# A change to a kernel

A Trainium2 kernel in Tile for eight cores. Each change is traced through the code before it is run; then its result is given, and at the end why.

## The inputs

From the reference program:

~~~python
D_MODEL = 1024
BATCH = 1
SEQ = 1024
DEPTH = 2
GRID_W = 64
EPS = 1e-6
ROPE_THETA = 10000.0
Q_BLOCK = 128
MLA_HEADS = 6
MLA_NOPE = 64
MLA_ROPE = 32
MLA_V = 64
MLA_QK = MLA_NOPE + MLA_ROPE
Q_LORA = 256
KV_LORA = 128
MLA_WIDTH = MLA_HEADS * MLA_V
NA_HEADS = 6
NA_DIM = 64
NA_WIDTH = NA_HEADS * NA_DIM
NA_KR_MAX = 8
NA_KC = 16
DIFF_HEADS = 4
DIFF_QK = 32
DIFF_V = 2 * DIFF_QK
DIFF_WIDTH = DIFF_HEADS * DIFF_V
MIX_WIDTH = MLA_WIDTH + NA_WIDTH + DIFF_WIDTH
IN_SIZES = (Q_LORA, KV_LORA, MLA_ROPE, 3 * NA_WIDTH, 3 * DIFF_WIDTH, MLA_WIDTH, NA_WIDTH, DIFF_WIDTH)
N_IN = sum(IN_SIZES)
IN_SPLITS = tuple(sum(IN_SIZES[:i + 1]) for i in range(len(IN_SIZES) - 1))
kernel_name = "hybrid_mla_natten_diff_encoder"
_drawn_inputs = setup_float32
def setup_float32(seed: int = 0) -> dict:
    key = jax.random.key(0)
    ks = jax.random.split(key, 24)
    f32 = jnp.float32
    L = DEPTH
    def nrm(k, shape, s):
        return jax.random.normal(k, shape, f32) * s
    def gain(k, shape):
        return 1.0 + 0.05 * jax.random.normal(k, shape, f32)
    return {
        "x": jax.random.normal(ks[0], (BATCH, SEQ, D_MODEL), f32),
        "c": jax.random.normal(ks[1], (BATCH, D_MODEL), f32),
        "ada_w": nrm(ks[2], (L, D_MODEL, 3 * D_MODEL), 0.5 * D_MODEL ** -0.5),
        "ada_b": nrm(ks[3], (L, 3 * D_MODEL), 0.02),
        "norm_g": gain(ks[4], (L, D_MODEL)),
        "w_in": nrm(ks[5], (L, D_MODEL, N_IN), D_MODEL ** -0.5),
        "q_lat_g": gain(ks[6], (L, Q_LORA)),
        "w_uq": nrm(ks[7], (L, Q_LORA, MLA_HEADS * MLA_QK), Q_LORA ** -0.5),
        "kv_lat_g": gain(ks[8], (L, KV_LORA)),
        "w_ukv": nrm(ks[9], (L, KV_LORA, MLA_HEADS * (MLA_NOPE + MLA_V)), KV_LORA ** -0.5),
        "mla_q_g": gain(ks[10], (L, MLA_QK)),
        "mla_k_g": gain(ks[11], (L, MLA_QK)),
        "na_q_g": gain(ks[12], (L, NA_DIM)),
        "na_k_g": gain(ks[13], (L, NA_DIM)),
        "na_rpb": nrm(ks[14], (L, NA_HEADS, 2 * NA_KR_MAX - 1, 2 * NA_KC - 1), 0.1),
        "diff_q_g": gain(ks[15], (L, DIFF_QK)),
        "diff_k_g": gain(ks[16], (L, DIFF_QK)),
        "lam_q1": nrm(ks[17], (L, DIFF_QK), 0.1),
        "lam_k1": nrm(ks[18], (L, DIFF_QK), 0.1),
        "lam_q2": nrm(ks[19], (L, DIFF_QK), 0.1),
        "lam_k2": nrm(ks[20], (L, DIFF_QK), 0.1),
        "subln_g": gain(ks[21], (L, DIFF_V)),
        "w_out": nrm(ks[22], (L, MIX_WIDTH, D_MODEL), MIX_WIDTH ** -0.5),
    }
def setup_float32(seed=0):
    import zlib
    import numpy as np
    out = dict(_drawn_inputs(seed))
    spreads = {}
    factors = {'ada_b': 4.734,
     'norm_g': 7.898,
     'q_lat_g': 8.0,
     'w_uq': 4.107,
     'kv_lat_g': 8.0,
     'mla_q_g': 8.0,
     'mla_k_g': 8.0,
     'na_q_g': 8.0,
     'na_k_g': 8.0,
     'na_rpb': 8.0,
     'diff_q_g': 8.0,
     'diff_k_g': 8.0,
     'lam_q1': 8.0,
     'lam_k1': 8.0,
     'lam_q2': 8.0,
     'lam_k2': 8.0,
     'subln_g': 8.0}
    for name, (base, spread) in spreads.items():
        noise = np.random.default_rng([zlib.crc32(name.encode()), seed]).standard_normal(out[name].shape)
        drawn = base * np.exp(spread * noise) if base else spread * noise
        out[name] = __import__('jax').numpy.asarray(drawn.astype(out[name].dtype))
    for name, factor in factors.items():
        out[name] = (out[name] * factor).astype(out[name].dtype)
    return out
def setup_inputs():
    return {k: jnp.asarray(v).astype(jnp.bfloat16) for k, v in setup_float32(0).items()}
~~~

## The kernel

This version passes the check below. Parts that the changes do not touch are left out, as marked.

~~~python
import math
import ml_dtypes
import numpy as np
import concourse.bass as bass
from concourse import mybir
from concourse.expressions import smax, smin
F32 = mybir.dt.float32
F16 = mybir.dt.float16
BF = mybir.dt.bfloat16
AF = mybir.ActivationFunctionType
ALU = mybir.AluOpType
AX = mybir.AxisListType
ET = mybir.EngineType
EPS = 1e-6
GROUP = [list(range(8))]
def input_shard_spec():
    a = ("core_a", "core_b", "hbm")
    return {"x": (None, a, None), "ada_w": (None, None, a), "ada_b": (None, a)}
def _mask_table():
    m = np.full((8, 128, 5, 128), -1e30, np.float32)
    p = np.arange(128)
    for c in range(8):
# ... lines 23 to 52 left out
def kernel(tc, ins, outs):
    nc = tc.nc
    out = outs[0]
    V, A, G, PE, SP = nc.vector, nc.scalar, nc.gpsimd, nc.tensor, nc.sync
# ... lines 57 to 65 left out
    rp_d = [nc.dram_tensor(f"rpad{l}", [94, 127], BF) for l in range(2)]
    scr_d = nc.dram_tensor("scratch", [4, 8], F16)
    gn_d = nc.dram_tensor("gath_na", [8, 128, 1158], F16)
# ... lines 69 to 74 left out
    with st:
        cp = st.enter_context(tc.tile_pool(name="const", bufs=1))
        wk = st.enter_context(tc.tile_pool(name="work", bufs=1))
        gp = st.enter_context(tc.tile_pool(name="gath", bufs=1))
        ps = st.enter_context(tc.psum_pool(name="ps", bufs=1))
        st.enter_context(tc.manual_schedule(engines={ET.SP, ET.PE}))
        def pS(shape=(128, 512), dt=F32, name="pS"):
            return ps.tile(list(shape), dt, name=name, tag="s", bufs=3)
        def pT(shape=(128, 512), dt=F32, name="pT"):
            return ps.tile(list(shape), dt, name=name, tag="t", bufs=3)
        def small(shape, dt=F32, name="sm"):
            return ps.tile(list(shape), dt, name=name, tag="sm", bufs=2)
        def tl(shape, dt=F32, name="t", tag=None, bufs=1):
            return wk.tile(list(shape), dt, name=name, tag=tag or name, bufs=bufs)
        def bc(ap, shape):
            return ap.broadcast_to(list(shape))
        mt = cp.tile([128, 8, 98], F16, name="mt")
        V.memset(mt[:], 0.0)
        mTn = [cp.tile([128, 128], F16, name=f"mTn{i}") for i in range(3)]
        for t in mTn:
            V.memset(t[:], 0.0)
        gd = gp.tile([128, 8, 1284], F16, name="gd")
        gm = gp.tile([128, 8, 1926], F16, name="gm")
        sd = gp.tile([128, 1284], F16, name="sd")
        sm_ = gp.tile([128, 1926], F16, name="sm_")
        sn = gp.tile([128, 1158], F16, name="sn")
# ... lines 101 to 105 left out
        for v_ in (sd_v, sm_v, sn_v):
            V.memset(v_[:, :, 64:65], 1.0)
        vrow = cp.tile([22, 128], BF, name="vrow")
        A.dma_start(vrow[0:8, :], ins["c"][0].rearrange("(k p) -> k p", p=128))
        identb = cp.tile([128, 128], BF, name="identb")
        SP.dma_start(identb[:], identb_d[:, :])
        A.dma_start(vrow[8:14, :], ins["ada_b"].rearrange("l (k p) -> (l k) p", p=128))
        x_tok = cp.tile([128, 1024], BF, name="x_tok")
        SP.dma_start(x_tok[:], ins["x"][0])
        A.dma_start(vrow[14:22, :], ins["norm_g"][0].rearrange("(k p) -> k p", p=128))
        def load_ada(l):
            t = tl([128, 8, 384], BF, name=f"ada{l}", tag="wD" if l == 0 else "wA")
            SP.dma_start(t[:], ins["ada_w"][l].rearrange("(k p) n -> p k n", p=128))
            return t
        ada = {0: load_ada(0)}
        sel = cp.tile([6, 384], F16, name="sel")
        SP.dma_start(sel[:], sel_d[:, :])
        ident16 = cp.tile([128, 128], F16, name="ident16")
        SP.dma_start(ident16[:], ident16_d[:, :])
        ident32 = cp.tile([128, 128], F32, name="ident32")
        SP.dma_start(ident32[:], ident_d[:, :])
        WG = {"A": (1824, 2336), "B": (0, 416), "C": (800, 1568), "D": (416, 800), "E": (1568, 1824), "F": (2336, 3360)}
        def load_w(l, g):
            a, b = WG[g]
            t = tl([128, 8, b - a], BF, name=f"w{g}{l}", tag=f"w{g}")
            src = ins["w_in"][l].rearrange("(k p) n -> p k n", p=128)[:, :, a:b]
            if b - a > 512:
                m = (b - a) // 2
                SP.dma_start(t[:, :, 0:m], src[:, :, 0:m])
                SP.dma_start(t[:, :, m:], src[:, :, m:])
            else:
                SP.dma_start(t[:], src)
            return t
        def load_wout(l):
            t = tl([128, 8, 1024], BF, name=f"wout{l}", tag="wF")
            src = ins["w_out"][l].rearrange("(k p) n -> p k n", p=128)
            SP.dma_start(t[:, 4:8], src[:, 4:8])
            SP.dma_start(t[:, 0:4], src[:, 0:4])
            return t
        def load_lat(l):
            ukv = tl([128, 768], BF, name=f"ukv{l}", tag="ukv")
            SP.dma_start(ukv[:], ins["w_ukv"][l])
            uq = tl([128, 2, 576], BF, name=f"uq{l}", tag="uq")
            SP.dma_start(uq[:], ins["w_uq"][l].rearrange("(k p) n -> p k n", p=128))
            return uq, ukv
# ... lines 151 to 153 left out
        rope = cp.tile([128, 64], F32, name="rope")
        G.dma_start(rope[:], rope_d[bass.ds(pid * 128, 128), :])
        for nm in ("diff_k_g", "mla_k_g", "diff_q_g", "mla_q_g", "na_k_g", "na_q_g"):
            n = ins[nm].shape[-1]
            G.dma_start(grow[0:1, :, go[nm]:go[nm] + n], ins[nm].rearrange("(a l) n -> a l n", a=1))
        W = {0: {}, 1: {}}
        ng = {}
        W[0]["A"] = load_w(0, "A")
        W[0]["E"] = load_w(0, "E")
        onesb = cp.tile([1, 128], BF, name="onesb")
        V.memset(onesb[:], 1.0)
        eps = cp.tile([128, 1], F32, name="eps")
        V.memset(eps[:], EPS)
        sixty = cp.tile([128, 1], F32, name="sixty")
# ... lines 168 to 170 left out
        vec = cp.tile([128, 22], F32, name="vec")
        V.tensor_copy(vec[:], pv_[:])
        sc = cp.tile([128, 8], F32, name="sc")
        sc2 = cp.tile([128, 8, 2], F16, name="sc2")
        A.activation(sc[:], vec[:, 0:8], AF.Exp, scale=-1.0)
        V.tensor_scalar(sc[:], sc[:], 1e30, 1.0, ALU.min, ALU.add)
        V.reciprocal(sc[:], sc[:])
        V.tensor_tensor(sc[:], sc[:], vec[:, 0:8], ALU.mult)
        V.tensor_copy(sc2[:, :, 0], sc[:])
        V.tensor_tensor(sc2[:, :, 1], sc[:], sc2[:, :, 0], ALU.subtract)
        modg = {}
        def mod_vec(l):
            pm = small([128, 3, 2], name="pmod")
            for q in range(3):
                for k in range(8):
                    PE.matmul(pm[:, q, :], ada[l][:, k, q * 128:(q + 1) * 128], sc2[:, k, :], start=(k == 0), stop=(k == 7))
            mc = tl([128, 3], name="mc")
            V.tensor_tensor(mc[:], pm[:, :, 0], vec[:, 8 + 3 * l:11 + 3 * l], ALU.add)
            V.tensor_tensor(mc[:], mc[:], pm[:, :, 1], ALU.add)
            m2 = tl([128, 3, 2], F16, name="m2")
            V.tensor_copy(m2[:, :, 0], mc[:])
            V.tensor_tensor(m2[:, :, 1], mc[:], m2[:, :, 0], ALU.subtract)
            pmt = small([6, 128], F16, name="pmodT")
            PE.transpose(pmt[:], m2[:].rearrange("p q t -> p (q t)"), ident16[:])
            modr = tl([6, 128], F16, name="modr")
            V.tensor_copy(modr[:], pmt[:])
            return modr
        def mod_send(l, modr):
            modg[l] = tl([6, 8, 128], F16, name=f"modg{l}", tag="modg")
            with tc.collective(replica_groups=GROUP, shared_outs=[modg[l][:]], sems=1) as c_:
                inc = c_.remote_dma_broadcast_einops(modg[l][:], modr[:], remote_sem=c_.sems[0], repeat="R p f -> S p R f")
                c_.wait_inc(c_.sems[0], inc, acquire=[modg[l][:]])
        def mod_bc(dst, l, which, half):
            for i in range(4):
                r_, q = divmod(8 * which + 4 * half + i, 3)
                PE.matmul(dst[:, i * 128:(i + 1) * 128], sel[:, q * 128:(q + 1) * 128], modg[l][:, r_, :], start=True, stop=True)
        def rstd(ss, name, bias=None):
            n = ss.shape[-1]
            r = tl([128, n], name=name, tag="rs", bufs=6)
            A.activation(r[:], ss, AF.Ln, bias=eps[:] if bias is None else bias)
            A.activation(r[:], r[:], AF.Exp, scale=-0.5)
            return r
        def w4(name):
            return tl([128, 1024], name=name, tag="w4", bufs=2)
        junk = tl([128, 1024], BF, name="junk", tag="hlT")
# ... lines 216 to 228 left out
        gb, RT, neglam = {}, {}, {}
        lam_init = [0.8 - 0.6 * math.exp(-0.3 * l) for l in range(2)]
        def gains(l):
            g_ = cp.tile([128, 576], BF, name=f"gb{l}")
            pg = small([128, 512], name="pg")
            PE.matmul(pg[:, 0:384], onesb[:], grow[0:1, l, 0:384], start=True, stop=True)
            (V.tensor_copy if l == 0 else A.copy)(g_[:, 0:384], pg[:, 0:384])
            gb[l] = g_
            RT[l] = {}
        def table(l, nm, eng):
            o = {"dk": 352, "dq": 320, "mk": 160, "mq": 64}[nm]
            g_ = gb[l]
            c_ = cp.tile([128, 64], F32, name=f"rt_{nm}{l}")
            eng.tensor_tensor(c_[:, 0:32], g_[:, o:o + 32], rope[:, 0:32], ALU.mult)
            eng.tensor_tensor(c_[:, 32:48], g_[:, o + 16:o + 32], rope[:, 32:48], ALU.mult)
            eng.tensor_tensor(c_[:, 48:64], g_[:, o:o + 16], rope[:, 48:64], ALU.mult)
            RT[l][nm] = c_
        def lam(l):
            g_ = gb[l]
            pg = small([128, 512], name="pg")
            PE.matmul(pg[:, 0:192], onesb[:], grow[0:1, l, 384:576], start=True, stop=True)
            sub = cp.tile([128, 64], F32, name=f"sub{l}")
            A.activation(sub[:], pg[:, 0:64], AF.Copy, scale=1.0 - lam_init[l])
            A.copy(g_[:, 448:576], pg[:, 64:192])
            gb[l, "sub"] = sub
            lv = cp.tile([128, 64], F32, name=f"lv{l}")
            ls = cp.tile([128, 2], F32, name=f"ls{l}")
            G.tensor_tensor(lv[:, 0:32], g_[:, 448:480], g_[:, 480:512], ALU.mult)
            G.tensor_tensor(lv[:, 32:64], g_[:, 512:544], g_[:, 544:576], ALU.mult)
            V.tensor_reduce(ls[:], lv[:].rearrange("p (a n) -> p a n", a=2), AX.X, ALU.add)
            A.activation(ls[:], ls[:], AF.Exp)
            nl = cp.tile([128, 1], F32, name=f"nl{l}")
            V.tensor_tensor(nl[:], ls[:, 1:2], ls[:, 0:1], ALU.subtract)
            V.tensor_scalar(nl[:], nl[:], -lam_init[l], None, ALU.add)
            neglam[l] = nl
        mod_send(0, mod_vec(0))
        SP.dma_start(scr_d[0:1, 0:1], modg[0][0:1, 0, 0:1])
        gains(0)
        table(0, "dk", V)
        table(0, "mk", G)
        table(0, "dq", G)
        table(0, "mq", G)
        rt_ = {}
        for l in range(2):
            rt_[l] = cp.tile([94, 31], BF, name=f"rpt{l}")
# ... lines 274 to 276 left out
        latg = cp.tile([128, 2, 384], BF, name="latg")
        def load_latg(l):
            SP.dma_start(latg[:, l, 256:384], ins["kv_lat_g"][l:l + 1, :].broadcast_to([128, 128]))
            SP.dma_start(latg[:, l, 0:256], ins["q_lat_g"][l:l + 1, :].broadcast_to([128, 256]))
# ... lines 281 to 283 left out
        mask = cp.tile([128, 640], BF, name="mask")
        G.dma_start(mask[:], mask_d[bass.ds(pid, 1), :, :].rearrange("a p n -> (a p) n"))
        for nm in ("subln_g", "lam_q1", "lam_k1", "lam_q2", "lam_k2"):
            n = ins[nm].shape[-1]
            G.dma_start(grow[0:1, :, go[nm]:go[nm] + n], ins[nm].rearrange("(a l) n -> a l n", a=1))
        flip = cp.tile([128, 128], BF, name="flip")
        SP.dma_start(flip[:], flip_d[:, :])
        seln = cp.tile([128, 256], F16, name="seln")
        SP.dma_start(seln[:], seln_d[:, 0:256])
        def bias_rows(l):
            rp_ = tl([94, 127], BF, name=f"rpp{l}")
            G.memset(rp_[:], 0.0)
            G.tensor_scalar(rp_[:, 48:79], rt_[l][:, ::-1], 8.0, 0.0, ALU.mult, ALU.add)
            SP.dma_start(rp_d[l][:, :], rp_[:])
        BT = {}
        def load_bt(l, ja, jb):
            if ja == 0:
                BT[l] = tl([128, 5, 6, 128], BF, name=f"bt{l}", tag="bt")
            bt = BT[l]
            for j in range(ja, jb):
                for kr in range(2):
                    for qr in range(2):
                        base = rp_d[l][bass.ds(dr0 + (2 * j + kr - qr), 1), :]
                        src = bass.AP(base.tensor, base.offset, [[1, 64], [15 * 127, 6], [1, 64]])
                        SP.dma_start(bt[kr * 64:(kr + 1) * 64, j, :, qr * 64:(qr + 1) * 64], src)
        def mask_bt(l):
            for j in range(5):
                G.tensor_tensor(BT[l][:, j, :, :], BT[l][:, j, :, :],
                                bc(mask[:, j * 128:(j + 1) * 128].unsqueeze(1), [128, 6, 128]), ALU.add)
        def hT_pair(l):
            hhT = tl([128, 1024], F16, name=f"hhT{l}", tag="hhT")
            hlT = tl([128, 1024], F16, name=f"hlT{l}", tag="hlT") if l == 0 else None
            return hhT, hlT
        for l in range(2):
            bias_rows(l)
        pmc = small([128, 24], name="pmc")
        for r_ in range(8):
            PE.matmul(pmc[:, 3 * r_:3 * r_ + 3], modg[0][:, r_, :], sel[:, ::128], start=True, stop=True)
# ... lines 322 to 336 left out
        def layer(l, hT):
# ... lines 338 to 340 left out
            g_ = gb[l]
            def proj(dst, wt, a, b, lo):
                lo = lo if two else 0
                for k in range(8):
                    PE.matmul(dst, hh[:, k * 128:(k + 1) * 128], wt[:, k, a:b], start=(k == 0), stop=(k == 7 and not lo))
                if lo:
                    for k in range(8):
                        PE.matmul(dst[:, 0:lo], hl[:, k * 128:(k + 1) * 128], wt[:, k, a:a + lo], start=False, stop=(k == 7))
            def sums(srcs, H, d, n, name):
                sq = tl([128, H, d], name="sq" + name, tag="sq")
                o = 0
                for s_ in srcs:
                    k = s_.shape[1]
                    A.activation(sq[:, o:o + k], s_, AF.Square, scale=n ** -0.5)
                    o += k
                ss = tl([128, H], name="ss" + name, tag="ss", bufs=4)
                V.tensor_reduce(ss[:], sq[:], AX.X, ALU.add)
                return ss
            def rope_raw(dst, src, tab, H, name, eng=V):
                u = tl([128, H, 32], name="ru" + name, tag="ru", bufs=2)
                v4 = src.rearrange("p h (a e) -> p h a e", a=2)
                eng.tensor_tensor(u[:].rearrange("p h (a e) -> p h a e", a=2), v4[:, :, ::-1, :],
                                bc(tab[:, 32:64].rearrange("p (a e) -> p a e", a=2).unsqueeze(1), [128, H, 2, 16]), ALU.mult)
                eng.tensor_tensor(dst, src, bc(tab[:, 0:32].unsqueeze(1), [128, H, 32]), ALU.mult)
                eng.tensor_tensor(dst, dst, u[:], ALU.add)
            def scaled(r, rs, H, d, hi, lo, eng):
                rb = bc(rs[:].unsqueeze(2), [128, H, d])
                if not two:
                    eng.tensor_tensor(hi, r, rb, ALU.mult)
                    return
                t = tl([128, H, d], name="tsc", tag="tsc", bufs=2)
                eng.tensor_tensor(t[:], r, rb, ALU.mult)
                A.copy(hi, t[:])
                eng.tensor_tensor(lo, t[:], hi, ALU.subtract)
            def transposes(dst, src_of, n, rows, eng):
                pt = small([128, 1024], F16, name="ptr")
                for i in range(n):
                    PE.transpose(pt[0:rows, i * 128:(i + 1) * 128], src_of(i), ident16[:])
                eng(dst, pt[0:rows, 0:n * 128])
# ... lines 380 to 398 left out
            def send_d():
                if two:
                    transposes(sd[0:96, 0:1024], lambda i: kst[:, i, :], 8, 96, V.tensor_copy)
                    cc.remote_dma_broadcast_einops(gd[:], sd[:], remote_sem=cc.sems[0], repeat="R p f -> S p R f")
                    return
                pt = small([128, 1024], F16, name="ptr")
                for b in range(3):
                    n = 96 if b < 2 else 64
                    PE.transpose(pt[0:n, b * 128:(b + 1) * 128], kst[:, 3 * b:3 * b + n // 32, :].rearrange("p u d -> p (u d)"), ident16[:])
                V.tensor_copy(sd[0:96, 640:896], pt[0:96, 0:256])
                V.tensor_copy(sd[0:64, 896:1024], pt[0:64, 256:384])
                cc.remote_dma_broadcast_einops(gd[:, :, 640:1284], sd[:, 640:1284], remote_sem=cc.sems[0], repeat="R p f -> S p R f")
# ... lines 411 to 430 left out
            def t_lat():
                if two:
                    transposes(lT[:], lambda i: lat2[:, i // 3, (i % 3) * 128:(i % 3 + 1) * 128], 6, 128, V.tensor_copy)
                else:
                    transposes(lT[:, 0:384], lambda i: lat[:, i * 128:(i + 1) * 128], 3, 128, V.tensor_copy)
            def na_head(p_, o, name, hi, lo, eng):
                src = p_[:, 0:384].rearrange("p (h e) -> p h e", e=64)
                ss = sums([src], 6, 64, 64, name)
                r = tl([128, 6, 64], name="r" + name, tag="r", bufs=2)
                V.tensor_tensor(r[:], src, bc(g_[:, o:o + 64].unsqueeze(1), [128, 6, 64]), ALU.mult)
                rs = rstd(ss[:], "rs" + name)
                scaled(r[:], rs, 6, 64, hi, lo, eng)
            mxs, out_d = {}, []
            def S(kind, u):
                if kind not in mxs:
                    mxs[kind] = tl([128, 8, 2], name="mx" + kind, tag="mx", bufs=3)
                mx = mxs[kind]
                def na(i, j0, j1):
                    n = (j1 - j0) * 128
                    s_ = pS(name="sn")
                    qq = q1T[:, u, :] if two else q1T[0:96, u, :]
                    kk = kna[:, j0:j1, u * 128:(u + 1) * 128] if two else kna[0:96, j0:j1, u * 128:(u + 1) * 128]
                    PE.matmul(s_[:, 0:n], qq, kk, start=True, stop=False)
                    for j in range(j0, j1):
                        PE.matmul(s_[:, (j - j0) * 128:(j - j0 + 1) * 128], BT[l][:, j, u, :], flip[:], start=False, stop=(j == j1 - 1))
                    V.tensor_reduce(mx[:, u, i:i + 1], s_[:, 0:n], AX.X, ALU.max)
# ... lines 457 to 471 left out
                return [lambda: full(0), lambda: full(1)]
            def mrows(kind, u0, n, slot):
                mx = mxs[kind]
                mm = tl([128, 4], name="mm", bufs=2)
# ... lines 476 to 483 left out
                def rows():
                    pt = pS([128, 512], F16, name="ptm")
                    if kind == "n" and two:
                        PE.transpose(pt[0:4, 0:128], mna[:].rearrange("p h t -> p (h t)"), ident16[:])
                        A.copy(mTn[u0 // 2][0:4, :], pt[0:4, 0:128])
                        return
                    for i in range(n):
                        PE.transpose(pt[0:98, i * 128:(i + 1) * 128], mt[:, slot + i, :], ident16[:])
                    dst = {"d": qdT, "n": q1T, "m": qlT if two else qhT}[kind]
                    A.copy(dst[96:98, u0:u0 + n, :], pt[96:98, 0:n * 128].rearrange("p (u t) -> p u t", t=128))
                return rows
            def P_of(pt_, n, scale):
                P = tl([128, 512], F16, name="P", tag="P", bufs=4)
                A.activation(P[:, 0:n], pt_[:, 0:n], AF.Exp, scale=scale)
                return P
            def ST(kind, u, pv):
                def na(j0, j1):
                    n = (j1 - j0) * 128
                    s_ = pT(name="stn")
                    PE.matmul(s_[:, 0:n], flip[:], BT[l][:, j0:j1, u, :], start=True, stop=False)
                    if two:
                        sl = seln[:, (u % 2) * 128:(u % 2 + 1) * 128]
                        PE.matmul(s_[:, 0:n], sl, bc(mTn[u // 2][:].unsqueeze(1), [128, j1 - j0, 128]), start=False, stop=False)
                    for j in range(j0, j1):
                        d = s_[:, (j - j0) * 128:(j - j0 + 1) * 128]
                        if two:
                            PE.matmul(d, kna[:, j, u * 128:(u + 1) * 128], q1T[:, u, :], start=False, stop=False)
                            PE.matmul(d, kna[:, j, u * 128:(u + 1) * 128], q2T[:, u, :], start=False, stop=(j == j1 - 1))
                        else:
                            PE.matmul(d, kna[0:98, j, u * 128:(u + 1) * 128], q1T[0:98, u, :], start=False, stop=(j == j1 - 1))
                    P = P_of(s_, n, 0.125)
                    def values():
                        for j in range(j0, j1):
                            PE.matmul(pv, P[:, (j - j0) * 128:(j - j0 + 1) * 128], kna[:, j, 768 + u * 65:833 + u * 65], start=(j == 0), stop=(j == 4))
                    return values
                def full(a):
                    s_ = pT(name="st" + kind)
                    for i in range(4):
                        j = a * 4 + i
                        d = s_[:, i * 128:(i + 1) * 128]
                        if kind == "d":
                            c0 = u * 128 if two else 640 + (u // 3) * 128
                            PE.matmul(d, gd[0:98, j, c0:c0 + 128], qdT[0:98, u, :], start=True, stop=True)
                        elif two:
                            c0 = u * 128
                            PE.matmul(d, gm[0:96, j, c0:c0 + 128], qhT[0:96, u, :], start=True, stop=False)
                            PE.matmul(d, gm[0:96, j, 768 + c0:896 + c0], qhT[0:96, u, :], start=False, stop=False)
                            PE.matmul(d, gm[0:98, j, c0:c0 + 128], qlT[0:98, u, :], start=False, stop=True)
                        else:
                            c0 = 768 + u * 128
                            PE.matmul(d, gm[0:98, j, c0:c0 + 128], qhT[0:98, u, :], start=True, stop=True)
                    P = P_of(s_, 512, (32 if kind == "d" else 96) ** -0.5)
                    def values():
                        for i in range(4):
                            j = a * 4 + i
                            v_ = gd[:, j, 1024 + (u // 2) * 65:1089 + (u // 2) * 65] if kind == "d" else gm[:, j, 1536 + u * 65:1601 + u * 65]
                            PE.matmul(pv, P[:, i * 128:(i + 1) * 128], v_, start=(j == 0), stop=(j == 7))
                    return values
                if kind == "n":
                    return [lambda: na(0, 3), lambda: na(3, 5)]
                return [lambda: full(0), lambda: full(1)]
            def out_T(k0, n, eng):
                pt = pS([128, 512], F16, name="pto")
                for i in range(n):
                    PE.transpose(pt[:, i * 128:(i + 1) * 128], ocat[:, (k0 + i) * 128:(k0 + i + 1) * 128], ident16[:])
                eng(oT[:, k0 * 128:(k0 + n) * 128], pt[:, 0:n * 128])
            def evac(pv, n, name):
                o = tl([128, n, 65], name="ev" + name, tag="ev", bufs=2)
                A.copy(o[:], pv[:])
                rl = tl([128, 4], name="rl", bufs=2)
                V.reciprocal(rl[:, 0:n], o[:, :, 64])
                return o, rl
            def fin_d(pv, hp):
                o, rl = evac(pv, 4, "d")
                rn = tl([128, 2], name="rn", bufs=2)
                V.tensor_scalar(rn[:], rl[:, 1::2], neglam[l][:], None, ALU.mult)
                G.tensor_tensor(o[:, 0::2, 0:64], o[:, 0::2, 0:64], bc(rl[:, 0::2].unsqueeze(2), [128, 2, 64]), ALU.mult)
                G.tensor_tensor(o[:, 1::2, 0:64], o[:, 1::2, 0:64], bc(rn[:].unsqueeze(2), [128, 2, 64]), ALU.mult)
                G.tensor_tensor(o[:, 0::2, 0:64], o[:, 0::2, 0:64], o[:, 1::2, 0:64], ALU.add)
                G.tensor_tensor(o[:, 1::2, 0:64], o[:, 0::2, 0:64], o[:, 0::2, 0:64], ALU.mult)
                sso = tl([128, 2], name="sso", bufs=2)
                V.tensor_reduce(sso[:], o[:, 1::2, 0:64], AX.X, ALU.add)
                rs = tl([128, 2], name="rsod", tag="rs", bufs=6)
                A.activation(rs[:], sso[:], AF.Ln, bias=eps[:], scale=1.0 / 64)
                A.activation(rs[:], rs[:], AF.Exp, scale=-0.5)
                G.tensor_tensor(o[:, 0::2, 0:64], o[:, 0::2, 0:64], bc(rs[:].unsqueeze(2), [128, 2, 64]), ALU.mult)
                c_ = slice(768 + 2 * hp * 64, 896 + 2 * hp * 64)
                G.tensor_tensor(ocat[:, c_].rearrange("p (h e) -> p h e", e=64), o[:, 0::2, 0:64],
                                sg[:, c_].rearrange("p (h e) -> p h e", e=64), ALU.mult)
                out_d.append(lambda: out_T(6 + hp, 1, A.copy))
            def fin_h(pv, u0, n, o, tail):
                c_ = slice(o + u0 * 64, o + (u0 + n) * 64)
                dst, gate = (t[:, c_].rearrange("p (h e) -> p h e", e=64) for t in (ocat, sg))
                if tail:
                    rl = tl([128, 4], name="rl", bufs=2)
                    V.reciprocal(rl[:, 0:n], pv[:, :, 64])
                    for i in range(n):
                        V.scalar_tensor_tensor(dst[:, i], pv[:, i, 0:64], rl[:, i:i + 1], gate[:, i], ALU.mult, ALU.mult)
                    return
                e, rl = evac(pv, n, "h")
                G.tensor_tensor(e[:, :, 0:64], e[:, :, 0:64], bc(rl[:, 0:n].unsqueeze(2), [128, n, 64]), ALU.mult)
                G.tensor_tensor(dst, e[:, :, 0:64], gate, ALU.mult)
            groups = [("d", 0, 4), ("d", 4, 4), ("m", 0, 3), ("m", 3, 3), ("n", 0, 3), ("n", 3, 3)]
            py = []
            def py_part(a, ks, first=False, last=False):
                if first:
                    py.append(pS(name=f"py{a}"))
                for k in ks:
                    PE.matmul(py[a][:], oT[:, k * 128:(k + 1) * 128], wo[:, k, a * 512:(a + 1) * 512],
                              start=(first and k == ks[0]), stop=(last and k == ks[-1]))
            s_seq = []
            slot = 0
            for kind, n in (("d", 8), ("m", 6), ("n", 6)):
                for u in range(n):
                    c_ = S(kind, u)
                    s_seq += [(c_[0], None), (c_[1], (kind, u - 1, 2, slot) if u % 2 else None)]
                    slot = (slot + u % 2 * 2) % 8
            late = []
            def s_step():
                for e in late:
                    e[0] -= 1
                while late and late[0][0] <= 0:
                    late.pop(0)[1]()
                if s_seq:
                    f, g = s_seq.pop(0)
                    f()
                    if g:
                        late.append([4, mrows(*g)])
            def steps(n):
                for _ in range(n):
                    s_step()
# ... lines 615 to 628 left out
            def send_n():
                if two:
                    transposes(sn[:, 0:768], lambda i: nk[:, i, :], 6, 128, A.copy)
                else:
                    G.tensor_scalar(sn[64:128, 0:768], w["ukv"][64:128, :], 0.0, 64.0, ALU.mult, ALU.add)
                    transposes(sn[0:64, 0:768], lambda i: nk[:, i, 0:64], 6, 64, A.copy)
                cc.remote_dma_broadcast_einops(gn_d[:, :, :], sn[:], remote_sem=cc.sems[2], repeat="R p f -> S R p f")
# ... lines 636 to 654 left out
            def send_m():
                if two:
                    transposes(sm_[0:96, 0:768], lambda i: kh[:, i, :], 6, 96, A.copy)
                    transposes(sm_[0:96, 768:1536], lambda i: kl[:, i, :], 6, 96, V.tensor_copy)
                    cc.remote_dma_broadcast_einops(gm[:], sm_[:], remote_sem=cc.sems[1], repeat="R p f -> S p R f")
                else:
                    transposes(sm_[0:96, 768:1536], lambda i: kh[:, i, :], 6, 96, V.tensor_copy)
                    cc.remote_dma_broadcast_einops(gm[:, :, 768:1926], sm_[:, 768:1926], remote_sem=cc.sems[1], repeat="R p f -> S p R f")
# ... lines 663 to 684 left out
            def t_dq():
                transposes(qdT[0:96].rearrange("p u t -> p (u t)"), lambda i: qst[:, i, :], 8, 96, A.copy)
# ... lines 687 to 725 left out
            def t_mq():
                transposes(qhT[0:96].rearrange("p u t -> p (u t)"), lambda i: qh[:, i, :], 6, 96, A.copy)
                if two:
                    transposes(qlT[0:96].rearrange("p u t -> p (u t)"), lambda i: ql[:, i, :], 6, 96, A.copy)
# ... lines 730 to 742 left out
            def t_nq():
                if two:
                    transposes(q1T[:].rearrange("p u t -> p (u t)"), lambda i: q1[:, i, :], 6, 128, A.copy)
                    transposes(q2T[:].rearrange("p u t -> p (u t)"), lambda i: q2[:, i, :], 6, 128, V.tensor_copy)
                else:
                    transposes(q1T[0:96].rearrange("p u t -> p (u t)"), lambda i: q1[:, i, 0:96], 6, 96, A.copy)
            if two:
                lam(0)
            gs, gt = w4("gs"), w4("gt")
            sg = tl([128, 1024], F16, name="sg")
            def gate_half(a):
                s_ = slice(a * 512, (a + 1) * 512)
                pg = (pS, pT)[a](name="pgate")
                proj(pg[:], w["F"], a * 512, (a + 1) * 512, 0)
                A.activation(gs[:, s_], pg[:], AF.Relu, bias=sixty[:])
                A.activation(gt[:, s_], gs[:, s_], AF.Exp, scale=-1.0, bias=sixty[:])
                A.activation(gt[:, s_], gt[:, s_], AF.Ln, bias=1.0)
                A.activation(gt[:, s_], gt[:, s_], AF.Exp, scale=-1.0)
            def gate_fin():
                V.scalar_tensor_tensor(sg[:, 0:768], gs[:, 0:768], -60.0, gt[:, 0:768], ALU.add, ALU.mult)
                d_ = slice(768, 1024)
                V.scalar_tensor_tensor(gt[:, d_], gs[:, d_], -60.0, gt[:, d_], ALU.add, ALU.mult)
                G.tensor_tensor(sg[:, d_].rearrange("p (h e) -> p h e", e=64), gt[:, d_].rearrange("p (h e) -> p h e", e=64),
                                bc(gb[l, "sub"][:].unsqueeze(1), [128, 4, 64]), ALU.mult)
# ... lines 767 to 778 left out
            gate_fin()
            t_nq()
            wo = load_wout(l)
            def next_mod():
                mod_send(1, mod_vec(1))
                SP.dma_start(scr_d[2:3, 0:1], modg[1][0:1, 7, 0:1])
                load_latg(1)
                ng[1] = tl([128, 1024], BF, name="ng1", tag="ng")
                SP.dma_start(ng[1][:], ins["norm_g"][1:2, :].broadcast_to([128, 1024]))
                for g in "AB":
                    W[1][g] = load_w(1, g)
                W[1]["uq"], W[1]["ukv"] = load_lat(1)
                W[1]["E"] = load_w(1, "E")
                W[1]["D"] = load_w(1, "D")
                gains(1)
                for nm in ("dk", "dq", "mk", "mq"):
                    table(1, nm, G)
                lam(1)
                return
            def mod_rows():
                AB = w4("A2"), w4("B2")
                for a in range(2):
                    s_ = slice(a * 512, (a + 1) * 512)
                    psc, psh = pS(name="psc"), pS(name="psh")
                    mod_bc(psc, 1, 1, a)
                    mod_bc(psh, 1, 0, a)
                    V.scalar_tensor_tensor(AB[0][:, s_], psc[:], 1.0, ng[1][:, s_], ALU.add, ALU.mult)
                    A.copy(AB[1][:, s_], psh[:])
                return AB
            mask_bt(l)
            ocat = tl([128, 1024], F16, name="ocat", tag="hk")
            oT = tl([128, 1024], F16, name="oT", tag="hlT")
            pend = []
            def flush(keep=0):
                while len(pend) > keep:
                    pend.pop(0)()
            def values_then(v_, kind, u, u0, n, pv):
                def g():
                    v_()
                    if u < u0 + n - 1:
                        return
                    if kind == "d":
                        fin_d(pv, u0 // 4)
                    else:
                        fin_h(pv, u0, n, 384 if kind == "n" else 0, kind == "n" and u0 == 3)
                return g
            fill = []
            while len(s_seq) > 31:
                s_step()
            for gi, (kind, u0, n) in enumerate(groups):
                if gi == 2 and two:
                    next_mod()
                if gi == 3:
                    fill.append(out_d[0])
                if gi == 4:
                    fill.append(out_d[1])
                if gi == 5:
                    while s_seq or late:
                        s_step()
                    AB = mod_rows() if two else None
                    fill += [lambda: out_T(0, 3, A.copy), lambda: py_part(0, (6, 7, 0), first=True), lambda: py_part(0, (1, 2)),
                             lambda: py_part(1, (6, 7, 0), first=True), lambda: py_part(1, (1, 2))]
                pv = small([128, n, 65], name="pv" + kind)
                for u in range(u0, u0 + n):
                    c_ = ST(kind, u, pv[:, u - u0, :])
                    pend.append(c_[0]())
                    flush(2)
                    s_step()
                    if fill:
                        fill.pop(0)()
                    pend.append(values_then(c_[1](), kind, u, u0, n, pv))
                    flush(2)
                    s_step()
            flush()
            while fill:
                fill.pop(0)()
            out_T(3, 3, V.tensor_copy)
            if two:
                W[1]["C"] = load_w(1, "C")
            for a in range(2):
                py_part(a, (3, 4, 5), last=True)
            if two:
                W[1]["F"] = load_w(1, "F")
                load_bt(1, 0, 5)
            return py, gbc, AB
        py, gbc, (A2, B2) = layer(0, hT0)
# ... lines 865 to 887 left out
        py, gbc, _ = layer(1, hT1)
# ... lines 889 to 895 left out
        with tc.collective(replica_groups=GROUP, shared_outs=[gm[:]], sems=1) as c_:
            inc = c_.remote_dma_broadcast_einops(fin, xo[:], remote_sem=c_.sems[0], repeat="R p f -> S p R f")
            c_.wait_inc(c_.sems[0], inc, acquire=[gm[:]])
        SP.dma_start(out[0].rearrange("(r p) f -> p r f", r=8), fin)
~~~

## The check

Each version is built for the chip and then run in the instruction-level simulator with its race detector on. The run must end, and the outputs must be finite and agree with the reference within bounds. A version can fail by a data race, a semaphore race, a deadlock, NaN or inf, wrong values, a read of memory that it has not written, or a refusal by the build. The simulator fills memory that was never written with NaN and refuses most reads of bytes that still belong to an earlier tile. Tile gives a tile its slot at its first write; tiles of one tag take their slots in the order in which the code first writes them, while other ready work may be reordered; a deadlock over slots is found when the kernel is built.

## Change 1, to the kernel above

~~~diff
--- before.py
+++ after.py
@@ -179,21 +179,25 @@
         V.tensor_copy(sc2[:, :, 0], sc[:])
         V.tensor_tensor(sc2[:, :, 1], sc[:], sc2[:, :, 0], ALU.subtract)
         modg = {}
-        def mod_vec(l):
-            pm = small([128, 3, 2], name="pmod")
+        def mod_vec(l, run):
+            pm = small([128, 3, 2], name="pmod") if l == 0 else pS([128, 3, 2], name="pmod")
             for q in range(3):
                 for k in range(8):
                     PE.matmul(pm[:, q, :], ada[l][:, k, q * 128:(q + 1) * 128], sc2[:, k, :], start=(k == 0), stop=(k == 7))
             mc = tl([128, 3], name="mc")
-            V.tensor_tensor(mc[:], pm[:, :, 0], vec[:, 8 + 3 * l:11 + 3 * l], ALU.add)
-            V.tensor_tensor(mc[:], mc[:], pm[:, :, 1], ALU.add)
             m2 = tl([128, 3, 2], F16, name="m2")
-            V.tensor_copy(m2[:, :, 0], mc[:])
-            V.tensor_tensor(m2[:, :, 1], mc[:], m2[:, :, 0], ALU.subtract)
-            pmt = small([6, 128], F16, name="pmodT")
-            PE.transpose(pmt[:], m2[:].rearrange("p q t -> p (q t)"), ident16[:])
             modr = tl([6, 128], F16, name="modr")
-            V.tensor_copy(modr[:], pmt[:])
+            def f1():
+                V.tensor_tensor(mc[:], pm[:, :, 0], vec[:, 8 + 3 * l:11 + 3 * l], ALU.add)
+                V.tensor_tensor(mc[:], mc[:], pm[:, :, 1], ALU.add)
+                V.tensor_copy(m2[:, :, 0], mc[:])
+                V.tensor_tensor(m2[:, :, 1], mc[:], m2[:, :, 0], ALU.subtract)
+            def f2():
+                pmt = small([6, 128], F16, name="pmodT") if l == 0 else pS([6, 128], F16, name="pmodT")
+                PE.transpose(pmt[:], m2[:].rearrange("p q t -> p (q t)"), ident16[:])
+                V.tensor_copy(modr[:], pmt[:])
+            run(2, f1)
+            run(4, f2)
             return modr
         def mod_send(l, modr):
             modg[l] = tl([6, 8, 128], F16, name=f"modg{l}", tag="modg")
@@ -261,7 +265,7 @@
             V.tensor_tensor(nl[:], ls[:, 1:2], ls[:, 0:1], ALU.subtract)
             V.tensor_scalar(nl[:], nl[:], -lam_init[l], None, ALU.add)
             neglam[l] = nl
-        mod_send(0, mod_vec(0))
+        mod_send(0, mod_vec(0, lambda n, f: f()))
         SP.dma_start(scr_d[0:1, 0:1], modg[0][0:1, 0, 0:1])
         gains(0)
         table(0, "dk", V)
@@ -306,10 +310,9 @@
                         base = rp_d[l][bass.ds(dr0 + (2 * j + kr - qr), 1), :]
                         src = bass.AP(base.tensor, base.offset, [[1, 64], [15 * 127, 6], [1, 64]])
                         SP.dma_start(bt[kr * 64:(kr + 1) * 64, j, :, qr * 64:(qr + 1) * 64], src)
-        def mask_bt(l):
-            for j in range(5):
-                G.tensor_tensor(BT[l][:, j, :, :], BT[l][:, j, :, :],
-                                bc(mask[:, j * 128:(j + 1) * 128].unsqueeze(1), [128, 6, 128]), ALU.add)
+        def mask_bt(l, j):
+            G.tensor_tensor(BT[l][:, j, :, :], BT[l][:, j, :, :],
+                            bc(mask[:, j * 128:(j + 1) * 128].unsqueeze(1), [128, 6, 128]), ALU.add)
         def hT_pair(l):
             hhT = tl([128, 1024], F16, name=f"hhT{l}", tag="hhT")
             hlT = tl([128, 1024], F16, name=f"hlT{l}", tag="hlT") if l == 0 else None
@@ -547,33 +550,42 @@
                 for i in range(n):
                     PE.transpose(pt[:, i * 128:(i + 1) * 128], ocat[:, (k0 + i) * 128:(k0 + i + 1) * 128], ident16[:])
                 eng(oT[:, k0 * 128:(k0 + n) * 128], pt[:, 0:n * 128])
+            def after(n, f):
+                late.append([n, f])
             def evac(pv, n, name):
                 o = tl([128, n, 65], name="ev" + name, tag="ev", bufs=2)
                 A.copy(o[:], pv[:])
-                rl = tl([128, 4], name="rl", bufs=2)
-                V.reciprocal(rl[:, 0:n], o[:, :, 64])
-                return o, rl
+                return o, tl([128, 4], name="rl", bufs=2)
+            def heads(t, c_):
+                return t[:, c_].rearrange("p (h e) -> p h e", e=64)
             def fin_d(pv, hp):
                 o, rl = evac(pv, 4, "d")
                 rn = tl([128, 2], name="rn", bufs=2)
-                V.tensor_scalar(rn[:], rl[:, 1::2], neglam[l][:], None, ALU.mult)
-                G.tensor_tensor(o[:, 0::2, 0:64], o[:, 0::2, 0:64], bc(rl[:, 0::2].unsqueeze(2), [128, 2, 64]), ALU.mult)
-                G.tensor_tensor(o[:, 1::2, 0:64], o[:, 1::2, 0:64], bc(rn[:].unsqueeze(2), [128, 2, 64]), ALU.mult)
-                G.tensor_tensor(o[:, 0::2, 0:64], o[:, 0::2, 0:64], o[:, 1::2, 0:64], ALU.add)
-                G.tensor_tensor(o[:, 1::2, 0:64], o[:, 0::2, 0:64], o[:, 0::2, 0:64], ALU.mult)
                 sso = tl([128, 2], name="sso", bufs=2)
-                V.tensor_reduce(sso[:], o[:, 1::2, 0:64], AX.X, ALU.add)
-                rs = tl([128, 2], name="rsod", tag="rs", bufs=6)
-                A.activation(rs[:], sso[:], AF.Ln, bias=eps[:], scale=1.0 / 64)
-                A.activation(rs[:], rs[:], AF.Exp, scale=-0.5)
-                G.tensor_tensor(o[:, 0::2, 0:64], o[:, 0::2, 0:64], bc(rs[:].unsqueeze(2), [128, 2, 64]), ALU.mult)
+                rs = tl([128, 2], name="rsod", bufs=2)
+                oa, ob = o[:, 0::2, 0:64], o[:, 1::2, 0:64]
                 c_ = slice(768 + 2 * hp * 64, 896 + 2 * hp * 64)
-                G.tensor_tensor(ocat[:, c_].rearrange("p (h e) -> p h e", e=64), o[:, 0::2, 0:64],
-                                sg[:, c_].rearrange("p (h e) -> p h e", e=64), ALU.mult)
-                out_d.append(lambda: out_T(6 + hp, 1, A.copy))
+                def f1():
+                    V.reciprocal(rl[:], o[:, :, 64])
+                    V.tensor_scalar(rn[:], rl[:, 1::2], neglam[l][:], None, ALU.mult)
+                    G.tensor_tensor(oa, oa, bc(rl[:, 0::2].unsqueeze(2), [128, 2, 64]), ALU.mult)
+                    G.tensor_tensor(ob, ob, bc(rn[:].unsqueeze(2), [128, 2, 64]), ALU.mult)
+                    G.tensor_tensor(oa, oa, ob, ALU.add)
+                    G.tensor_tensor(ob, oa, oa, ALU.mult)
+                def f2():
+                    V.tensor_reduce(sso[:], ob, AX.X, ALU.add)
+                def f3():
+                    A.activation(rs[:], sso[:], AF.Ln, bias=eps[:], scale=1.0 / 64)
+                    A.activation(rs[:], rs[:], AF.Exp, scale=-0.5)
+                    G.tensor_tensor(oa, oa, bc(rs[:].unsqueeze(2), [128, 2, 64]), ALU.mult)
+                    G.tensor_tensor(heads(ocat, c_), oa, heads(sg, c_), ALU.mult)
+                after(1, f1)
+                after(5, f2)
+                after(6, f3)
+                after(9, lambda: out_T(6 + hp, 1, A.copy))
             def fin_h(pv, u0, n, o, tail):
                 c_ = slice(o + u0 * 64, o + (u0 + n) * 64)
-                dst, gate = (t[:, c_].rearrange("p (h e) -> p h e", e=64) for t in (ocat, sg))
+                dst, gate = heads(ocat, c_), heads(sg, c_)
                 if tail:
                     rl = tl([128, 4], name="rl", bufs=2)
                     V.reciprocal(rl[:, 0:n], pv[:, :, 64])
@@ -581,8 +593,11 @@
                         V.scalar_tensor_tensor(dst[:, i], pv[:, i, 0:64], rl[:, i:i + 1], gate[:, i], ALU.mult, ALU.mult)
                     return
                 e, rl = evac(pv, n, "h")
-                G.tensor_tensor(e[:, :, 0:64], e[:, :, 0:64], bc(rl[:, 0:n].unsqueeze(2), [128, n, 64]), ALU.mult)
-                G.tensor_tensor(dst, e[:, :, 0:64], gate, ALU.mult)
+                def f1():
+                    V.reciprocal(rl[:, 0:n], e[:, :, 64])
+                    G.tensor_tensor(e[:, :, 0:64], e[:, :, 0:64], bc(rl[:, 0:n].unsqueeze(2), [128, n, 64]), ALU.mult)
+                    G.tensor_tensor(dst, e[:, :, 0:64], gate, ALU.mult)
+                after(1, f1)
             groups = [("d", 0, 4), ("d", 4, 4), ("m", 0, 3), ("m", 3, 3), ("n", 0, 3), ("n", 3, 3)]
             py = []
             def py_part(a, ks, first=False, last=False):
@@ -602,8 +617,10 @@
             def s_step():
                 for e in late:
                     e[0] -= 1
-                while late and late[0][0] <= 0:
-                    late.pop(0)[1]()
+                now = [e for e in late if e[0] <= 0]
+                late[:] = [e for e in late if e[0] > 0]
+                for e in now:
+                    e[1]()
                 if s_seq:
                     f, g = s_seq.pop(0)
                     f()
@@ -748,6 +765,10 @@
                     transposes(q1T[0:96].rearrange("p u t -> p (u t)"), lambda i: q1[:, i, 0:96], 6, 96, A.copy)
             if two:
                 lam(0)
+                gains(1)
+                for nm in ("dk", "dq", "mk", "mq"):
+                    table(1, nm, G)
+                lam(1)
             gs, gt = w4("gs"), w4("gt")
             sg = tl([128, 1024], F16, name="sg")
             def gate_half(a):
@@ -779,33 +800,31 @@
             gate_fin()
             t_nq()
             wo = load_wout(l)
+            AB = []
             def next_mod():
-                mod_send(1, mod_vec(1))
-                SP.dma_start(scr_d[2:3, 0:1], modg[1][0:1, 7, 0:1])
-                load_latg(1)
-                ng[1] = tl([128, 1024], BF, name="ng1", tag="ng")
-                SP.dma_start(ng[1][:], ins["norm_g"][1:2, :].broadcast_to([128, 1024]))
-                for g in "AB":
-                    W[1][g] = load_w(1, g)
-                W[1]["uq"], W[1]["ukv"] = load_lat(1)
-                W[1]["E"] = load_w(1, "E")
-                W[1]["D"] = load_w(1, "D")
-                gains(1)
-                for nm in ("dk", "dq", "mk", "mq"):
-                    table(1, nm, G)
-                lam(1)
-                return
-            def mod_rows():
-                AB = w4("A2"), w4("B2")
-                for a in range(2):
-                    s_ = slice(a * 512, (a + 1) * 512)
-                    psc, psh = pS(name="psc"), pS(name="psh")
-                    mod_bc(psc, 1, 1, a)
-                    mod_bc(psh, 1, 0, a)
-                    V.scalar_tensor_tensor(AB[0][:, s_], psc[:], 1.0, ng[1][:, s_], ALU.add, ALU.mult)
-                    A.copy(AB[1][:, s_], psh[:])
-                return AB
-            mask_bt(l)
+                modr = mod_vec(1, after)
+                def f():
+                    mod_send(1, modr)
+                    SP.dma_start(scr_d[2:3, 0:1], modg[1][0:1, 7, 0:1])
+                    load_latg(1)
+                    ng[1] = tl([128, 1024], BF, name="ng1", tag="ng")
+                    SP.dma_start(ng[1][:], ins["norm_g"][1:2, :].broadcast_to([128, 1024]))
+                    for g in "AB":
+                        W[1][g] = load_w(1, g)
+                    W[1]["uq"], W[1]["ukv"] = load_lat(1)
+                    W[1]["E"] = load_w(1, "E")
+                    W[1]["D"] = load_w(1, "D")
+                after(5, f)
+            def mod_row(which, a):
+                if not AB:
+                    AB.extend((w4("A2"), w4("B2")))
+                s_ = slice(a * 512, (a + 1) * 512)
+                p_ = pS(name="pmr")
+                mod_bc(p_, 1, which, a)
+                if which:
+                    V.scalar_tensor_tensor(AB[0][:, s_], p_[:], 1.0, ng[1][:, s_], ALU.add, ALU.mult)
+                else:
+                    A.copy(AB[1][:, s_], p_[:])
             ocat = tl([128, 1024], F16, name="ocat", tag="hk")
             oT = tl([128, 1024], F16, name="oT", tag="hlT")
             pend = []
@@ -823,35 +842,34 @@
                         fin_h(pv, u0, n, 384 if kind == "n" else 0, kind == "n" and u0 == 3)
                 return g
             fill = []
-            while len(s_seq) > 31:
-                s_step()
-            for gi, (kind, u0, n) in enumerate(groups):
-                if gi == 2 and two:
-                    next_mod()
-                if gi == 3:
-                    fill.append(out_d[0])
-                if gi == 4:
-                    fill.append(out_d[1])
-                if gi == 5:
-                    while s_seq or late:
-                        s_step()
-                    AB = mod_rows() if two else None
-                    fill += [lambda: out_T(0, 3, A.copy), lambda: py_part(0, (6, 7, 0), first=True), lambda: py_part(0, (1, 2)),
-                             lambda: py_part(1, (6, 7, 0), first=True), lambda: py_part(1, (1, 2))]
-                pv = small([128, n, 65], name="pv" + kind)
-                for u in range(u0, u0 + n):
-                    c_ = ST(kind, u, pv[:, u - u0, :])
-                    pend.append(c_[0]())
-                    flush(2)
+            with tc.manual_schedule(engines={ET.DVE, ET.Pool, ET.Activation}):
+                while len(s_seq) > 31:
                     s_step()
-                    if fill:
-                        fill.pop(0)()
-                    pend.append(values_then(c_[1](), kind, u, u0, n, pv))
-                    flush(2)
-                    s_step()
-            flush()
-            while fill:
-                fill.pop(0)()
+                for gi, (kind, u0, n) in enumerate(groups):
+                    if gi == 1:
+                        for j in range(5):
+                            after(2 + 3 * j, lambda j=j: mask_bt(l, j))
+                    if gi == 3 and two:
+                        next_mod()
+                    if gi == 5:
+                        if two:
+                            fill += [lambda w_=w_, a=a: mod_row(w_, a) for a in range(2) for w_ in (1, 0)]
+                        fill += [lambda: out_T(0, 3, A.copy), lambda: py_part(0, (6, 7, 0), first=True), lambda: py_part(0, (1, 2)),
+                                 lambda: py_part(1, (6, 7, 0), first=True), lambda: py_part(1, (1, 2))]
+                    pv = small([128, n, 65], name="pv" + kind)
+                    for u in range(u0, u0 + n):
+                        c_ = ST(kind, u, pv[:, u - u0, :])
+                        for x in range(2):
+                            v_ = c_[x]()
+                            pend.append(values_then(v_, kind, u, u0, n, pv) if x else v_)
+                            flush(2)
+                            s_step()
+                            if fill:
+                                fill.pop(0)()
+                flush()
+                while fill:
+                    fill.pop(0)()
+                assert not late and not s_seq
             out_T(3, 3, V.tensor_copy)
             if two:
                 W[1]["C"] = load_w(1, "C")
~~~

### Trace

1. Hunks in order.
- `mod_vec(l, run)`: layer 1 takes `pS` (tag "s") in place of `small`; vector work goes into `f1`, `f2` run through `run`.
- `mod_send(0, mod_vec(0, lambda n, f: f()))`: immediate form.
- `mask_bt(l, j)`: one block j instead of five.
- `after`, `evac`, `heads`, `fin_d`, `fin_h`: epilogues split over `late`; `rsod` gets its own tag, 2 slots.
- `s_step`: runs every due entry, not only the head.
- `gains(1)`, `table(1, ..)`, `lam(1)` move to after `lam(0)`.
- `next_mod` goes from gi 2 to gi 3, with its send in `after(5, f)`; `mod_rows` becomes four `mod_row` fills; `mask_bt(l)` before the loop goes.
- Main loop: DVE, Pool and Activation in manual order; masks through `after(2 + 3 * j, ...)` at gi 1; `out_T` of d through `after(9)`; drain at gi 5 replaced by an assert.

2. `mod_vec(0)`: `f1` then `f2` run at once, in the old order. `pm` is [128, 3, 2] F32, 24 bytes a partition, one bank; `pmt` is [6, 128] F16, 256 bytes. Transpose output dtype equals input dtype. Vector reads of PSUM use one PSUM operand each. Closed.

3. `mod_vec(1)`, entered at gi 3. The matmuls to `pm` come first; entries are [2, f1], [4, f2], [5, f]. Step 2 writes `mc`, `m2`; step 4 writes `modr`; step 5 sends `modr` and loads `ng[1]`. Group 3 has 3 heads × 2 = 6 steps, so all three run inside it. `mod_row` starts at gi 5, after the fill is extended, so `modg[1]` and `ng[1]` are written earlier under those names. `pm` holds one of three "s" slots for two steps. Closed.

4. Moved gains. `gains(1)` writes `gb[1]` columns 0:384 from `grow`, tables read them, and `lam(1)` writes 448:576 before reading them. `subln_g` and the lam rows of `grow` are loaded before `layer`. Tile adds the waits. Closed.

5. `fin_d`. f1 at +1, f2 at +5, f3 at +6, `out_T` at +9. `o` is fully written by `A.copy(o[:], pv[:])`; `rl` by the reciprocal of four columns; `sso` before `rs`. Each `late` entry runs in a later step, so program order is f1, f2, f3, `out_T`. "ev" has two slots: d0's is last read at its f3, well before the third evac. `rl` has two slots likewise. Closed.

6. Does the late queue drain before the assert? Number steps from gi 1: gi 1 is 1–8, gi 2 is 9–14, gi 3 is 15–20, gi 4 is 21–26, gi 5 is 27–32. `fin_d(1)` is called once the last d value is popped, at step 10, and its `out_T` is due at step 19. The `fin_h` of gi 4 is called at step 28 and its f1 is due in that same step. The last `mrows` is counted in step 7. The tail fin appends nothing. Closed.

7. Where is each S entry issued? `s_seq` holds 8 × 2 + 6 × 2 + 6 × 2 = 40 entries: d is 0–15, m 16–27, n 28–39. `while len(s_seq) > 31` leaves at most 31, so at least 9 are gone before gi 0. Lines left out may pop more; that only moves S earlier. gi 0 pops 8, leaving 23 at most at gi 1. With exactly 23, step k pops entry 16 + k. Row makers: n pair (0,1) is entry 31, step 15, its rows at 19, first used at gi 4. Pair (2,3) is entry 35, step 19, rows at 23, used at 25. Pair (4,5) is entry 39, step 23, rows at 27, used at 29. Pair m (4,5): entry 27, step 11, rows at 15, used at 19. All in time.

8. Are the masks in time for the n entries of S? The entries are `after(2 + 3 * j, ...)`: j = 0 at step 2, 1 at 5, 2 at 8, 3 at 11, 4 at 14. ST reads BT first at gi 4, step 21, so the exponentials use a masked BT. S for head 0 is entry 28 (`na(0, 3)`, step 12) and entry 29 (second half, j 3 and 4, step 13). Blocks 0–3 are masked by step 11. Block 4 is masked at step 14, one step after `PE.matmul(s_[...], BT[l][:, j, u, :], flip[:], start=False, ...)` with j = 4 is written. `s_step` runs due entries before popping, but at step 13 that entry still has count 1. If more entries were popped earlier, the gap widens.

9. Is that a race? Tile records the matmul's read and the Pool write as a write after a read and orders them. The bytes were loaded by `load_bt`. So there is no race and no unwritten read; head 0 simply sees block 4 without its -1e30.

10. Does it matter, since a larger row maximum cancels in a softmax? `V.tensor_reduce(mx[:, u, i:i + 1], ...)` feeds the row subtracted in ST; the lines of `mrows` that combine it are partly left out. Gains `na_q_g` and `na_k_g` are about 8, and q and k are normalised to unit mean square, so q·k over 64 elements has spread near 8 × 8 × 8 = 512, and with scale 0.125 the logits spread about 64. Block 4 holds 128 keys, most of them outside a query's 16-column window. The largest outside key often beats the window's own maximum by tens.

11. What does P become there? `P = tl([128, 512], F16, ...)` with exp(0.125·(s − max)). F16's smallest subnormal is about 6e-8, exp(−16.6). A row whose maximum is too large by some 17 in logits stores zero for every allowed key; masked keys are zero already. Even a headroom offset of 11, all that F16's top would allow, leaves a limit near 28, well under the spread. `pv` column 64, multiplied by the ones column, is then 0.

12. Consequence in `fin_h` for group ("n", 0, 3): `V.reciprocal(rl[:, 0:n], e[:, :, 64])` gives inf, and `e × rl` is 0 × inf = NaN in `ocat`. 128 rows on each of eight cores make such rows practically certain, in layer 0 first. Wrong but finite rows would also arise, but inf comes first.

13. Remaining: `out_T(0, 3)` at step 31 reads m columns finished in gi 4; `py` takes two "s" slots after S has ended at step 23 and `ptm` at 27. No cycle of slots appears. Pool operands are all SBUF, as the Trainium skill requires of GpSimd.

14. Weighing: one fault, certain in program order on every schedule: block 4 is masked one step after head 0's maximum reads it. The hidden part of `mrows` is the only softening unknown. The forecast is a zero denominator, hence inf and NaN, ahead of finite wrong values.

Verdict before the run: it produces NaN or inf (chance of passing: 6 in 100).

### Result

The version produced NaN or inf.

~~~text
concourse.bass_interp.WorkerFailure: Worker process crashed during simulation: 1 (exit code 1), 2 (exit code 1), 3 (exit code 1), 4 (exit code 1), 5 (exit code 1), 6 (exit code 1), 7 (exit code 1), 8 (exit code 1)
Worker 1 raised bass_rust.NonfiniteError: rl_1677 has 2816 nonfinite elements, 11.458333333333332%
(The other workers' errors are in this exception's `raised`, and on stderr.)
~~~

## Trying a fix

Step 8 found it. In `rl_1677`, 2816 is 11.458% of 24576 = 128 × 3 × 64, the broadcast `rl` in `fin_h`: 44 reciprocals. `if gi == 1:` sets it off. All five masks must precede entry 28; starting at gi 0 keeps their spacing.

~~~diff
--- before.py
+++ after.py
@@ -847,5 +847,5 @@
                     s_step()
                 for gi, (kind, u0, n) in enumerate(groups):
-                    if gi == 1:
+                    if gi == 0:
                         for j in range(5):
                             after(2 + 3 * j, lambda j=j: mask_bt(l, j))
~~~

Counted from gi 0, the masks run at steps 2, 5, 8, 11 and 14, while `na(0, 3)` of head 0 is popped at step 20 when 31 entries remain. Up to five further pops in left-out lines still fit. Pool may wait earlier for the bias or mask loads, but these precede it in program order, so no cycle follows. A hidden slot or value fault after the first NaN remains the main risk. Chance of passing: 88 in 100.

The patched version passed the check.

The run confirms that starting the masks at gi 0 removes the failure; the patched version was not run on a chip. The patch cures the fault, and the masks stay staged, but gives up their start at gi 1. "All five masks must precede entry 28" is too strict: blocks 3 and 4 are read by entry 29. That layer 0's loads precede the masks, and that the left-out lines pop few enough entries, was guessed; the pass supports both. Masking all five blocks before the loop, as the kernel above does, would restore the same order; that was not run with the rest of change 1.

## Why change 1 failed

The rule, from the code: the row maximum that is subtracted must not exceed the maximum of the masked scores by more than F16 can absorb in P, or every allowed key becomes zero. Taking it over the same masked scores as the exponentials ensures that. Before the change `mask_bt(l)` stood before the loop and masked every block ahead of the n entries of S. A chip would be harmed too, because Tile's dependencies fix the same order of read and mask there; no chip run is shown.

The trace in hindsight. Steps 8 to 12 decided it.

False steps:
- Step 5, "Each `late` entry runs in a later step": an entry with count 1 runs in the `s_step` that follows its call, as step 6 itself says.
- Step 6, "its `out_T` is due at step 19": appended before step 10 with count 9, it is due at step 18.
- Step 7, m pair (4,5) "used at 19": head 4 is used first at step 17, still after its rows at 15.

Step 13's "at step 31" holds for layer 0; layer 1 has no `mod_row` fills, so `out_T(0, 3)` comes at step 27, still after the last m columns at step 22.

Step 10 rested on left-out lines, the arithmetic of `mrows`; the result supports it.

To carry over. When an in-place mask is moved onto a countdown queue beside a score queue, number the steps of both and check that every block is masked before the first pass that reads it, the row maximum included, not just before the exponentials.
